# A change to a kernel

A Trainium2 kernel in Tile for eight cores. Each change is traced through the code before it is run; then its result is given, and at the end why.

## The inputs

From the reference program:

~~~python
D_MODEL = 1024
BATCH = 1
SEQ = 4096
DEPTH = 1
N_MEM = 256
D_MIX = D_MODEL
D_GLA = D_MIX // 2
GLA_HEADS = 4
GLA_DK = (D_GLA // 2) // GLA_HEADS
GLA_DV = D_GLA // GLA_HEADS
GLA_RANK = 16
GLA_NORMALIZER = 16.0
CHUNK = 64
D_POOL = D_MIX // 4
POOL_WINDOWS = (2, 4, 8, 16)
POOL_GROUP = D_POOL // len(POOL_WINDOWS)
D_MEM = D_MIX - D_GLA - D_POOL
MEM_HEADS = 4
MEM_DH = D_MEM // MEM_HEADS
EPS = 1e-6
SPLIT_SIZES = (
    GLA_HEADS * GLA_DK,
    GLA_HEADS * GLA_DK,
    D_GLA,
    GLA_RANK,
    D_GLA,
    D_POOL,
    D_POOL,
    D_MEM,
    D_MEM,
)
D_IN = int(sum(SPLIT_SIZES))
SPLIT_IDX = [int(i) for i in np.cumsum(SPLIT_SIZES)[:-1]]
kernel_name = "hybrid_gla_pool_memxattn_block"
_drawn_inputs = setup_float32
def setup_float32(seed: int = 0) -> dict:
    key = jax.random.key(0)
    ks = jax.random.split(key, 14)
    f = jnp.float32
    return {
        "x": jax.random.normal(ks[0], (BATCH, SEQ, D_MODEL), f),
        "mem": jax.random.normal(ks[1], (BATCH, N_MEM, D_MODEL), f),
        "norm_g": 1.0 + 0.02 * jax.random.normal(ks[2], (D_MODEL,), f),
        "w_in": jax.random.normal(ks[3], (D_MODEL, D_IN), f) * D_MODEL ** -0.5,
        "w_gk_up": jax.random.normal(ks[4], (GLA_RANK, GLA_HEADS * GLA_DK), f) * GLA_RANK ** -0.5,
        "b_gk": 0.01 * jax.random.normal(ks[5], (GLA_HEADS * GLA_DK,), f),
        "gla_norm_g": 1.0 + 0.02 * jax.random.normal(ks[6], (GLA_DV,), f),
        "pool_w": jax.random.normal(ks[7], (len(POOL_WINDOWS), POOL_GROUP, POOL_GROUP), f) * POOL_GROUP ** -0.5,
        "pool_scale": 1.0 + 0.02 * jax.random.normal(ks[8], (D_POOL,), f),
        "mem_norm_g": 1.0 + 0.02 * jax.random.normal(ks[9], (D_MODEL,), f),
        "w_mem_kv": jax.random.normal(ks[10], (D_MODEL, 2 * D_MEM), f) * D_MODEL ** -0.5,
        "w_out": jax.random.normal(ks[11], (D_MIX, D_MODEL), f) * D_MIX ** -0.5,
        "final_g": 1.0 + 0.02 * jax.random.normal(ks[12], (D_MODEL,), f),
    }
def setup_float32(seed=0):
    import zlib
    import numpy as np
    out = dict(_drawn_inputs(seed))
    spreads = {}
    factors = {'norm_g': 3.26,
     'b_gk': 52.401,
     'gla_norm_g': 194.51,
     'pool_scale': 110.64,
     'mem_norm_g': 63.144,
     'final_g': 24.219}
    for name, (base, spread) in spreads.items():
        noise = np.random.default_rng([zlib.crc32(name.encode()), seed]).standard_normal(out[name].shape)
        drawn = base * np.exp(spread * noise) if base else spread * noise
        out[name] = __import__('jax').numpy.asarray(drawn.astype(out[name].dtype))
    for name, factor in factors.items():
        out[name] = (out[name] * factor).astype(out[name].dtype)
    return out
def setup_inputs():
    return {k: jnp.asarray(v).astype(jnp.bfloat16) for k, v in setup_float32(0).items()}
~~~

## The kernel

This version passes the check below. Lines that stand in the diff are not repeated here, as marked.

~~~python
import contextlib
import numpy as np
import ml_dtypes
import concourse.bass as bass
import concourse.libnrt as libnrt
from concourse import mybir
from concourse.libnrt import PhysicalAddress, get_dma_mask_from_physical
BF = mybir.dt.bfloat16
F32 = mybir.dt.float32
AF = mybir.ActivationFunctionType
OP = mybir.AluOpType
AX = mybir.AxisListType
ET = mybir.EngineType
NT = 4
KO = 8
# ... lines 16 to 23 stand in the diff
    )
def _mask(arm, src, dst):
    return get_dma_mask_from_physical(_phys(arm, src), _phys(arm, dst))
def _popc(m):
    return bin(m).count("1")
def _send(cc, arm, dst, src, sem, me, to):
    pa = PhysicalAddress.from_phys(_phys(arm, to), node_id=arm.node_id_4)
    cc.remote_dma(
        dst, src, remote_sem=sem, pid=pa.pnc, routing_id=pa.rid,
# ... lines 33 to 38 stand in the diff
    mem = ins["mem"].rearrange("b m d -> (b m) d")
    out = outs[0].rearrange("b t d -> (b t) d")
# ... lines 41 to 47 stand in the diff
        for pr in range(2):
            for half in range(2):
                w = WINDOWS[2 * pr + half]
                for t in range(16):
                    n = min(t + 1, w) if r == 0 else w
                    cnt[r, half * 64:(half + 1) * 64, pr * 16 + t] = 1.0 / n
    cnt_dram = nc.inline_tensor(cnt.reshape(8 * 128, 32), name="counts_f")
    winv = np.zeros((128, 2), np.float32)
    for pr in range(2):
        for half in range(2):
            winv[half * 64:(half + 1) * 64, pr] = 1.0 / WINDOWS[2 * pr + half]
    winv_dram = nc.inline_tensor(winv, name="winv_f")
    with contextlib.ExitStack() as st:
        cst = st.enter_context(tc.sbuf_pool(name="cst", bufs=1))
        wk = st.enter_context(tc.sbuf_pool(name="wk", bufs=2))
        early = contextlib.ExitStack()
        er = early.enter_context(tc.sbuf_pool(name="er", bufs=1))
        ps = st.enter_context(tc.psum_pool(name="ps", bufs=6))
        ptr = st.enter_context(tc.psum_pool(name="ptr", bufs=2))
        def mm():
            return ps.tile([128, 512], F32, name="mm", tag="mm")
# ... lines 69 to 111 stand in the diff
        winv_t = cst.tile([128, 2], F32, name="winv")
        D(out=winv_t[:], in_=winv_dram[:, :])
        cnt_t = cst.tile([128, 2, 16], F32, name="cnt")
        pid = nc.sync.partition_id()
        D(out=cnt_t[:].rearrange("p a b -> p (a b)"), in_=cnt_dram[bass.ds(pid * 128, 128), :])
        wo = cst.tile([128, KO, 1024], BF, name="wo")
        D(out=wo[:, 4:8], in_=w_out[:, 4:8])
# ... lines 119 to 201 stand in the diff
            cc_ = m[:].rearrange("p (c t) -> p c t", c=NT)
            V.tensor_tensor(cc_, cum[:], cum[:, :, 63:64].to_broadcast([128, 4, 128]), OP.subtract)
            eq = cst.tile([128, 4, 128], F32, name=f"eq{g}")
            ek = er.tile([128, 4, 128], F32, name=f"ek{g}")
            S.activation(ek[:], cc_, AF.Exp, scale=-1.0 / 16.0)
# ... lines 207 to 284 stand in the diff
                                       Eq[g][hs].rearrange("p c t -> p (c t)"), OP.mult, OP.mult)
        def scores(c):
            p = mm()
            for g in range(2):
# ... lines 289 to 315 stand in the diff
        def gate_chunk(hf, i, w, c0):
            p = feat(w, c0, 256, 256 * hf)
# ... lines 318 to 330 stand in the diff
                p = feat(wqm, 128 * g, 256, 256 * hf)
                qm[hf, g] = wk.tile([128, 256], BF, name="qm", tag=f"qm{g}")
                S.copy(qm[hf, g][:], p[:, 0:256])
        Pt = {}
        def att_scores(t):
            hf, lo = t // 2, 128 * (t % 2)
            sp = []
            mx = wk.tile([128, 4], F32, name="mx", tag="mx")
            for g in range(2):
                p = mm()
                T.matmul(p[:], qm[hf, g][:, lo:lo + 128], kmpad[:, g].rearrange("p h m -> p (h m)"), start=True, stop=True)
                V.reduce_max(mx[:, 2 * g:2 * g + 2], p[:].rearrange("p (h m) -> p h m", h=2), axis=AX.X)
                sp.append(p)
            nmx = wk.tile([128, 4], F32, name="nmx", tag="nmx")
            V.tensor_scalar(nmx[:], mx[:], -0.125, None, OP.mult)
            P = wk.tile([128, 4, 256], BF, name="P", tag="P")
            sm = wk.tile([128, 4], F32, name="sm", tag="sm")
            for h in range(4):
                S.activation(P[:, h, :], sp[h // 2][:, 256 * (h % 2):256 * (h % 2) + 256], AF.Exp,
                             bias=nmx[:, h:h + 1], scale=0.125, accum_out=sm[:, h:h + 1])
            rs = wk.tile([128, 4], F32, name="rs", tag="rs")
            V.reciprocal(rs[:], sm[:])
            for h in range(4):
                V.tensor_scalar(P[:, h, :], P[:, h, :], rs[:, h:h + 1], 0.5, OP.mult, OP.mult)
            Pt[t] = P
        PTt = {}
        def att_T(t):
            P = Pt[t]
            p = tr()
            for h in range(4):
                for mc in range(2):
                    T.transpose(p[:, 128 * (2 * h + mc):128 * (2 * h + mc) + 128], P[:, h, 128 * mc:128 * mc + 128], ident)
            PT = wk.tile([128, 8, 128], BF, name="PT", tag="PT")
            S.copy(PT[:].rearrange("p a t -> p (a t)"), p[:])
            PTt[t] = PT
        def att_out(t):
            hf, ls = t // 2, slice(128 * (t % 2), 128 * (t % 2) + 128)
            o = mm()
# ... lines 369 to 378 stand in the diff
            s2 = wk.tile([128, 1024], F32, name="s2", tag="yf")
            s4 = wk.tile([128, 1024], F32, name="s4", tag="yf")
            G.tensor_tensor(s2[:, 1:528], u[:, 1:528], u[:, 0:527], OP.add)
            if pr == 0:
                G.tensor_copy(s4[0:64, 16:528], s2[0:64, 16:528])
                G.tensor_tensor(s4[64:128, 16:528], s2[64:128, 16:528], s2[64:128, 14:526], OP.add)
            else:
                G.tensor_tensor(s4[:, 3:528], s2[:, 3:528], s2[:, 1:526], OP.add)
                G.tensor_tensor(s2[:, 7:528], s4[:, 7:528], s4[:, 3:524], OP.add)
                G.tensor_copy(s4[0:64, 16:528], s2[0:64, 16:528])
                G.tensor_tensor(s4[64:128, 16:528], s2[64:128, 16:528], s2[64:128, 8:520], OP.add)
            V.scalar_tensor_tensor(pooled[pr][:], s4[:, 16:528], winv_t[:, pr:pr + 1], u[:, 16:528], OP.mult, OP.subtract)
            tmp = wk.tile([128, 16], F32, name="ptmp", tag="ptmp")
            V.tensor_tensor(tmp[:], s4[:, 16:32], cnt_t[:, pr, :], OP.mult)
            V.tensor_tensor(pooled[pr][:, 0:16], tmp[:], u[:, 16:32], OP.subtract)
        def pool_out(hf):
            for pr in range(2):
                p = mm()
                T.matmul(p[:, 0:256], wpool[:, pr, :], pooled[pr][:, 256 * hf:256 * hf + 256], start=True, stop=True)
                V.scalar_tensor_tensor(mixT[hf][:, 4 + pr, :], p[:, 0:256], half[:, pr:pr + 1], gate[hf][:, 4 + pr, :],
                                       OP.mult, OP.mult)
        obs = {}
        def gla_o(t):
            ts_ = slice(128 * t, 128 * t + 128)
            o = mm()
            for h in range(4):
                g = h // 2
                hs = slice(128 * h, 128 * h + 128)
                T.matmul(o[:, hs], sT[t][:, h, :], v[t][:, hs], start=True, stop=False)
                T.matmul(o[:, hs], qpad[:, g, h % 2, ts_], Sp[g][t][:], start=False, stop=True)
            so = wk.tile([128, 4], F32, name="so", tag="so")
            junk = wk.tile([128, 1024], BF, name="junk", tag="junk", bufs=1)
            for h in range(4):
                S.activation(junk[:, 0:128], o[:, 128 * h:128 * h + 128], AF.Square, scale=128 ** -0.5, accum_out=so[:, h:h + 1])
            r = rstd_of(so[:], 4, "o")
            ob = wk.tile([128, 4, 128], BF, name="ob", tag="ob")
            V.tensor_tensor(ob[:], o[:].rearrange("p (h d) -> p h d", h=4), r[:].unsqueeze(2).to_broadcast([128, 4, 128]), OP.mult)
            obs[t] = ob
        def gla_T(t):
            hf, ls = t // 2, slice(128 * (t % 2), 128 * (t % 2) + 128)
            p = tr()
            for h in range(4):
                T.transpose(p[:, 128 * h:128 * h + 128], obs[t][:, h, :], ident)
            V.scalar_tensor_tensor(mixT[hf][:, 0:4, ls], p[:, 0:512].rearrange("p (h t) -> p h t", h=4), half[:, 2:3],
                                   gate[hf][:, 0:4, ls], OP.mult, OP.mult)
        out_v = out.rearrange("(r t p) d -> t r p d", t=NT, p=128)
# ... lines 425 to 442 stand in the diff
                    _send(cc, arm, land[t][:, rk - 1, :], y[:], cc.sems[t], rk, 0)
                else:
                    if t == 0:
                        cc.wait_entry_barrier(synchronizes=[l[:] for l in land])
                    nc.sync.dma_start(out=out_v[t, 0], in_=y[:])
# ... lines 448 to 517 stand in the diff
            gla_T(3)
            finish(cc, 3)
~~~

## The check

Each version is built for the chip and then run in the instruction-level simulator with its race detector on. The run must end, and the outputs must be finite and agree with the reference within bounds. A version can fail by a data race, a semaphore race, a deadlock, NaN or inf, wrong values, a read of memory that it has not written, or a refusal by the build. The simulator fills memory that was never written with NaN and refuses most reads of bytes that still belong to an earlier tile. Tile gives a tile its slot at its first write; tiles of one tag take their slots in the order in which the code first writes them, while other ready work may be reordered; a deadlock over slots is found when the kernel is built.

## Change 1, to the kernel above

~~~diff
--- before.py
+++ after.py
@@ -16,8 +16,10 @@
 EPS = 1e-6
 WINDOWS = (2, 4, 8, 16)
 GROUPS = [list(range(8))]
+WARM = (10, 2, 2)
 def input_shard_spec():
-    return {"x": (None, ("core_a", "core_b", "hbm"), None)}
+    rows = (None, ("core_a", "core_b", "hbm"), None)
+    return {"x": rows, "mem": rows}
 def _phys(arm, rank):
     return libnrt.logical_to_physical_core_id(
         arm.logical - arm.logical % 8 + rank, arm.node_id_4, trn_type="TRN2"
@@ -33,6 +35,9 @@
         dma_engine_mask=_mask(arm, me, to),
     )
 def kernel(tc, ins, outs):
+    with tc.manual_schedule(engines={ET.PE, ET.Activation, ET.DVE, ET.Pool, ET.SP}):
+        _body(tc, ins, outs)
+def _body(tc, ins, outs):
     nc = tc.nc
     V, S, G, T = nc.vector, nc.scalar, nc.gpsimd, nc.tensor
     x = ins["x"].rearrange("b t d -> (b t) d")
@@ -41,7 +46,7 @@
     w_in = ins["w_in"].rearrange("(ko p) n -> p ko n", p=128)
     w_kv = ins["w_mem_kv"].rearrange("(ko p) n -> p ko n", p=128)
     w_out = ins["w_out"].rearrange("(ko p) n -> p ko n", p=128)
-    c_np = np.concatenate([np.eye(128), np.triu(np.ones((128, 128)))], axis=1)
+    c_np = np.concatenate([np.eye(128), np.triu(np.ones((128, 128))), np.tile(np.eye(32), (4, 1))], axis=1)
     c_dram = nc.inline_tensor(c_np.astype(ml_dtypes.bfloat16), name="consts_bf")
     cnt = np.zeros((8, 128, 32), np.float32)
     for r in range(8):
@@ -69,43 +74,45 @@
         def tr():
             return ptr.tile([128, 1024], BF, name="tr", tag="tr")
         D = nc.sync.dma_start
+        rowsA = er.tile([8, 128], BF, name="rowsA")
+        S.dma_start(out=rowsA[:], in_=ins["norm_g"].rearrange("(k p) -> k p", p=128))
         S.preload_act_table_set("natural_log_exp_and_others")
-        consts = cst.tile([128, 256], BF, name="consts")
+        consts = cst.tile([128, 288], BF, name="consts")
         xs = [cst.tile([128, 1024], BF, name=f"x{t}") for t in range(NT)]
-        rows = er.tile([22, 128], BF, name="rows")
-        V.memset(rows[:], 0.0)
+        wvl = er.tile([128, KO, 544], BF, name="wvl")
+        D(out=xs[0][:], in_=x[0:128, :])
         D(out=consts[:], in_=c_dram[:, :])
-        D(out=xs[0][:], in_=x[0:128, :])
         D(out=xs[1][:], in_=x[128:256, :])
-        for o_, nm, n in ((0, "norm_g", 8), (8, "mem_norm_g", 8), (16, "b_gk", 2), (18, "pool_scale", 2), (20, "gla_norm_g", 1)):
-            D(out=rows[o_:o_ + n, :], in_=ins[nm].rearrange("(k p) -> k p", p=128))
-        for t in range(2, NT):
-            D(out=xs[t][:], in_=x[128 * t:128 * t + 128, :])
-        ident = consts[:, 0:128]
-        wA = er.tile([128, KO, 800], BF, name="wA")
-        D(out=wA[:, 0:4], in_=w_in[:, 0:4, 256:1056])
-        D(out=wA[:, 4:8], in_=w_in[:, 4:8, 256:1056])
+        D(out=wvl[:, 0:4], in_=w_in[:, 0:4, 512:1056])
+        D(out=xs[2][:], in_=x[256:384, :])
+        D(out=wvl[:, 4:8], in_=w_in[:, 4:8, 512:1056])
+        D(out=xs[3][:], in_=x[384:512, :])
+        wz = er.tile([128, 512], BF, name="wz")
+        V.memset(wz[:].bitcast(F32), 0.0)
+        rowsB = er.tile([14, 128], BF, name="rowsB")
+        V.memset(rowsB[:], 0.0)
         wup = er.tile([128, 256], BF, name="wup")
-        V.memset(wup[:], 0.0)
+        V.memset(wup[:].bitcast(F32), 0.0)
+        wpool = cst.tile([128, 2, 128], BF, name="wpool")
+        V.memset(wpool[:].rearrange("p a b -> p (a b)").bitcast(F32), 0.0)
         for j in range(4):
             D(out=wup[32 * j:32 * j + 16, :], in_=ins["w_gk_up"][:, :])
+        for o_, nm, n in ((0, "mem_norm_g", 8), (8, "b_gk", 2), (10, "pool_scale", 2), (12, "gla_norm_g", 1)):
+            D(out=rowsB[o_:o_ + n, :], in_=ins[nm].rearrange("(k p) -> k p", p=128))
+        mt = er.tile([32, 1024], BF, name="mt")
+        D(out=mt[:], in_=mem[:, :])
+        wqk = er.tile([128, KO, 512], BF, name="wqk")
+        D(out=wqk[:], in_=w_in[:, :, 0:512])
+        wkv = er.tile([128, KO, 512], BF, name="wkv")
+        D(out=wkv[:], in_=w_kv[:, :, :])
         wu = er.tile([128, KO, 256], BF, name="wu")
         D(out=wu[:], in_=w_in[:, :, 1552:1808])
-        wq = er.tile([128, KO, 256], BF, name="wq")
-        D(out=wq[:], in_=w_in[:, :, 0:256])
-        ms_ = [er.tile([128, 1024], BF, name=f"mem{t}") for t in range(2)]
-        for t in range(2):
-            D(out=ms_[t][:], in_=mem[128 * t:128 * t + 128, :])
-        wkv = er.tile([128, KO, 512], BF, name="wkv")
-        D(out=wkv[:], in_=w_kv[:, :, :])
         wqm = cst.tile([128, KO, 512], BF, name="wqm")
         D(out=wqm[:], in_=w_in[:, :, 2064:2576])
         wg = cst.tile([128, KO, 512], BF, name="wg")
         D(out=wg[:], in_=w_in[:, :, 1040:1552])
         wgp = cst.tile([128, KO, 256], BF, name="wgp")
         D(out=wgp[:], in_=w_in[:, :, 1808:2064])
-        wpool = cst.tile([128, 2, 128], BF, name="wpool")
-        V.memset(wpool[:], 0.0)
         for g in range(4):
             h = g % 2
             D(out=wpool[64 * h:64 * h + 64, g // 2, 64 * h:64 * h + 64], in_=ins["pool_w"][g])
@@ -119,83 +126,132 @@
         D(out=wo[:, 0:4], in_=w_out[:, 0:4])
         fg = cst.tile([128, 1024], BF, name="fg")
         D(out=fg[:], in_=ins["final_g"][:].partition_broadcast(128))
+        ident = consts[:, 0:128]
+        stack = consts[:, 256:288]
+        def zero(eng, ap):
+            eng.memset(ap.bitcast(F32), 0.0)
         mhalf = cst.tile([128, 4], F32, name="mhalf")
         G.memset(mhalf[:], -0.5)
         ones = er.tile([128, 4, 128], BF, name="ones")
         G.memset(ones[:], 1.0)
         G.memset(ones[:, :, 0:1], 0.0)
-        cols_ps = tr()
-        T.transpose(cols_ps[:, 0:22], rows[:], ident[0:22, 0:22])
-        cols = cst.tile([128, 21], F32, name="cols")
-        V.tensor_copy(cols[:], cols_ps[:, 0:21])
-        half = cst.tile([128, 3], F32, name="half")
-        V.tensor_scalar(half[:], cols[:, 18:21], 0.5, None, OP.mult)
+        lland = cst.tile([128, 7, 260], BF, name="lland")
+        zero(G, lland[:].rearrange("p a b -> p (a b)"))
+        hland = cst.tile([128, 2, 16], BF, name="hland")
+        zero(G, hland[:].rearrange("p a b -> p (a b)"))
+        qpad = cst.tile([128, 2, 2, 512], BF, name="qpad")
+        zero(G, qpad[:].rearrange("p a b c -> p (a b c)"))
+        kpad = er.tile([128, 8, 384], BF, name="kpad")
+        zero(V, kpad[:].rearrange("p a b -> p (a b)"))
+        sT = [cst.tile([128, 4, 128], BF, name=f"sT{c}") for c in range(NT)]
+        for c in range(NT):
+            zero(V, sT[c][:].rearrange("p a b -> p (a b)"))
+        kmpad = cst.tile([128, 2, 2, 256], BF, name="kmpad")
+        vmpad = cst.tile([128, 4, 384], BF, name="vmpad")
+        def warm(n):
+            p = mm()
+            for _ in range(n):
+                T.matmul(p[:], wz[:, 0:128], wz[:], start=True, stop=True)
+        warm(WARM[0])
+        colsA_ps = tr()
+        T.transpose(colsA_ps[:, 0:8], rowsA[:], ident[0:8, 0:8])
+        cols = cst.tile([128, 8], F32, name="cols")
+        V.tensor_copy(cols[:], colsA_ps[:, 0:8])
         def rstd_of(ss, n, tag):
+            p = ss.shape[0]
             a = wk.tile([128, n], F32, name="rsa" + tag, tag="rsa" + tag)
-            V.tensor_scalar(a[:], ss, EPS, None, OP.add)
+            G.tensor_scalar(a[0:p], ss, EPS, None, OP.add)
             r = wk.tile([128, n], F32, name="rsr" + tag, tag="rsr" + tag)
-            G.tensor_tensor(r[:], a[:], mhalf[:, 0:n], OP.pow)
+            G.tensor_tensor(r[0:p], a[0:p], mhalf[0:p, 0:n], OP.pow)
             return r
-        def norm_T(src, dstT, tok, gcols):
+        def norm(src, n):
             junk = wk.tile([128, 1024], BF, name="junk", tag="junk", bufs=1)
             ss = wk.tile([128, 1], F32, name="ssx", tag="ssx")
-            S.activation(junk[:], src[:], AF.Square, scale=1.0 / 32.0, accum_out=ss[:])
-            r = rstd_of(ss[:], 1, "x")
+            S.activation(junk[0:n, :], src[:], AF.Square, scale=1.0 / 32.0, accum_out=ss[0:n])
+            return rstd_of(ss[0:n], 1, "x")
+        def normalised(src, r, n):
             xn = er.tile([128, 1024], BF, name="xn", tag="xn", bufs=2)
-            V.tensor_scalar(xn[:], src[:], r[:], None, OP.mult)
+            V.tensor_scalar(xn[0:n, :], src[:], r[0:n], None, OP.mult)
+            return xn
+        def transposed(xn, n):
             p = tr()
             for k in range(KO):
-                T.transpose(p[:, 128 * k:128 * k + 128], xn[:, 128 * k:128 * k + 128], ident)
-            V.tensor_tensor(
-                dstT[:, :, tok], p[:].rearrange("p (k t) -> p k t", k=KO),
-                gcols.unsqueeze(2).to_broadcast([128, KO, 128]), OP.mult,
-            )
-        xT = cst.tile([128, KO, 512], BF, name="xT")
-        for t in range(NT):
-            norm_T(xs[t], xT, slice(128 * t, 128 * t + 128), cols[:, 0:8])
-        def zero(ap):
-            G.memset(ap.bitcast(F32), 0.0)
-        kpad = [er.tile([128, 2, 384], BF, name=f"kpad{c}") for c in range(NT)]
-        for c in range(NT):
-            zero(kpad[c][:].rearrange("p a b -> p (a b)"))
-        lland = cst.tile([128, 7, 260], BF, name="lland")
-        zero(lland[:].rearrange("p a b -> p (a b)"))
-        hland = cst.tile([128, 2, 16], BF, name="hland")
-        zero(hland[:].rearrange("p a b -> p (a b)"))
-        qpad = cst.tile([128, 2, 2, 512], BF, name="qpad")
-        zero(qpad[:].rearrange("p a b c -> p (a b c)"))
-        sT = [cst.tile([128, 4, 128], BF, name=f"sT{c}") for c in range(NT)]
-        for c in range(NT):
-            zero(sT[c][:].rearrange("p a b -> p (a b)"))
-        kmpad = cst.tile([128, 2, 2, 256], BF, name="kmpad")
-        zero(kmpad[:].rearrange("p a b c -> p (a b c)"))
-        vmpad = cst.tile([128, 2, 2, 384], BF, name="vmpad")
-        zero(vmpad[:].rearrange("p a b c -> p (a b c)"))
+                T.transpose(p[:, n * k:n * k + n], xn[0:n, 128 * k:128 * k + 128], ident[0:n, 0:n])
+            return p
+        def times_g(dst, p, n, g):
+            V.tensor_tensor(dst, p[:, 0:KO * n].rearrange("p (k t) -> p k t", k=KO),
+                            g.unsqueeze(2).to_broadcast([128, KO, n]), OP.mult)
         def feat(w, c0, n=512, t0=0):
             p = mm()
             for k in range(KO):
                 T.matmul(p[:, 0:n], w[:, k, c0:c0 + 128], xT[:, k, t0:t0 + n], start=k == 0, stop=k == KO - 1)
             return p
+        xT = cst.tile([128, KO, 512], BF, name="xT")
+        v = [cst.tile([128, 512], BF, name=f"v{t}") for t in range(NT)]
+        def v_proj(t):
+            p = mm()
+            for k in range(KO):
+                T.matmul(p[:], xT[:, k, 128 * t:128 * t + 128], wvl[:, k, 0:512], start=k == 0, stop=k == KO - 1)
+            S.copy(v[t][:], p[:])
+        def x_out(t, p):
+            times_g(xT[:, :, 128 * t:128 * t + 128], p, 128, cols[:])
+        r = [norm(xs[0], 128), norm(xs[1], 128)]
+        xn = [normalised(xs[0], r[0], 128), normalised(xs[1], r[1], 128)]
+        p0 = transposed(xn[0], 128)
+        x_out(0, p0)
+        warm(WARM[1])
+        p1 = transposed(xn[1], 128)
+        r += [norm(xs[2], 128), norm(xs[3], 128)]
+        xn.append(normalised(xs[2], r[2], 128))
+        x_out(1, p1)
+        warm(WARM[2])
+        p2 = transposed(xn[2], 128)
+        v_proj(0)
+        xn.append(normalised(xs[3], r[3], 128))
+        x_out(2, p2)
+        p3 = transposed(xn[3], 128)
+        v_proj(1)
+        x_out(3, p3)
+        zero(G, kmpad[:].rearrange("p a b c -> p (a b c)"))
+        zero(G, vmpad[:].rearrange("p a b -> p (a b)"))
         lr_ps = mm()
         for i in range(2):
             for j in range(4):
-                T.matmul(lr_ps[32 * j:32 * j + 32, :], wA[:, 4 * i + j, 768:800], xT[:, 4 * i + j, :],
+                T.matmul(lr_ps[32 * j:32 * j + 32, :], wvl[:, 4 * i + j, 512:544], xT[:, 4 * i + j, :],
                          start=i == 0, stop=i == 1, tile_position=(0, 32 * j))
         lr = er.tile([128, 512], BF, name="lr")
         V.tensor_copy(lr[:], lr_ps[:])
-        Eq, Ek, Em, El = [], [], [], []
+        colsB_ps = tr()
+        T.transpose(colsB_ps[:, 0:14], rowsB[:], ident[0:14, 0:14])
+        colsB = cst.tile([128, 13], F32, name="colsB")
+        V.tensor_copy(colsB[:], colsB_ps[:, 0:13])
+        half = cst.tile([128, 3], F32, name="half")
+        V.tensor_scalar(half[:], colsB[:, 10:13], 0.5, None, OP.mult)
+        v_proj(2)
+        Eq, Ek, Em, El, zs = [], [], [], [], []
         Bt = cst.tile([128, 2], F32, name="Bt")
+        sp, mn, cum = [], [], []
         for g in range(2):
             z = mm()
             T.matmul(z[:], wup[:, 128 * g:128 * g + 128], lr[:], start=True, stop=True)
-            bg = cols[:, 16 + g:17 + g]
-            a = er.tile([128, 512], F32, name="gka", tag="gka")
+            bg = colsB[:, 8 + g:9 + g]
+            a = er.tile([128, 512], F32, name=f"gka{g}")
             S.activation(a[:], z[:], AF.Abs, bias=bg)
             S.activation(a[:], a[:], AF.Exp, scale=-1.0)
             S.activation(a[:], a[:], AF.Ln, bias=1.0)
-            m = er.tile([128, 512], F32, name="gkm", tag="gkm")
+            m = er.tile([128, 512], F32, name="gkm", tag="gkm", bufs=2)
             V.tensor_scalar(m[:], z[:], bg, 0.0, OP.add, OP.min)
-            V.tensor_tensor(m[:], m[:], a[:], OP.subtract)
+            sp.append(a)
+            mn.append(m)
+        v_proj(3)
+        rm = norm(mt, 32)
+        S.preload_act_table_set("exp_and_others")
+        mn_ = normalised(mt, rm, 32)
+        pm = transposed(mn_, 32)
+        mT = er.tile([128, KO, 32], BF, name="mT")
+        for g in range(2):
+            m = mn[g]
+            V.tensor_tensor(m[:], m[:], sp[g][:], OP.subtract)
             cum = er.tile([128, 4, 128], F32, name="cum", tag="cum")
             V.tensor_tensor_scan(cum[:].rearrange("p c t -> p (c t)"), ones[:].rearrange("p c t -> p (c t)"),
                                  m[:], 0.0, OP.mult, OP.add)
@@ -207,78 +263,90 @@
             S.activation(eq[:], cc_, AF.Exp, scale=1.0 / 16.0)
             em = cst.tile([128, 4], F32, name=f"em{g}")
             S.activation(em[:], cum[:, :, 63], AF.Exp, scale=1.0 / 16.0)
-            el = cst.tile([128, 4], F32, name=f"el{g}")
-            V.tensor_tensor(el[:], em[:], eq[:, :, 127], OP.mult)
             V.reduce_sum(Bt[:, g:g + 1], cum[:, :, 127], axis=AX.X)
-            Eq.append(eq); Ek.append(ek); Em.append(em); El.append(el)
-        v = [cst.tile([128, 512], BF, name=f"v{t}") for t in range(NT)]
-        for t in range(NT):
-            p = mm()
-            for k in range(KO):
-                T.matmul(p[:], xT[:, k, 128 * t:128 * t + 128], wA[:, k, 256:768], start=k == 0, stop=k == KO - 1)
-            S.copy(v[t][:], p[:])
+            Eq.append(eq); Ek.append(ek); Em.append(em)
+            if g == 0:
+                times_g(mT[:], pm, 32, colsB[:, 0:8])
+        k_ps = [feat(wqk, 256)]
+        kv_ps = mm()
+        for i in range(2):
+            for j in range(4):
+                T.matmul(kv_ps[32 * j:32 * j + 32, :], mT[:, 4 * i + j, :], wkv[:, 4 * i + j, :],
+                         start=i == 0, stop=i == 1, tile_position=(0, 32 * j))
+        kvs = er.tile([128, 512], BF, name="kvs")
+        S.copy(kvs[:], kv_ps[:])
+        k_ps.append(feat(wqk, 384))
+        kvT_ps = mm()
+        for j in range(4):
+            T.matmul(kvT_ps[:, 32 * j:32 * j + 32], kvs[:, 128 * j:128 * j + 128], stack, start=True, stop=True)
+        kvT = cst.tile([128, 128], BF, name="kvT")
+        S.copy(kvT[:], kvT_ps[:, 0:128])
+        kvall = cst.tile([128, 8, 128], BF, name="kvall")
+        with tc.collective(replica_groups=GROUPS, shared_outs=[kvall[:]], sems=1, stream="mem") as cc:
+            cc.remote_dma_broadcast_einops(kvall[:], kvT[:], remote_sem=cc.sems[0], repeat="R p f -> S p R f")
+            cc.wait_inc(cc.sems[0], 16, acquire=[kvall[:]])
         kd = [er.tile([128, 512], BF, name=f"kd{g}") for g in range(2)]
         for g in range(2):
-            p = feat(wA, 128 * g)
-            V.tensor_tensor(kd[g][:], p[:], Ek[g][:].rearrange("p c t -> p (c t)"), OP.mult)
+            V.tensor_tensor(kd[g][:], k_ps[g][:], Ek[g][:].rearrange("p c t -> p (c t)"), OP.mult)
+        for g in range(2):
+            el = cst.tile([128, 4], F32, name=f"el{g}")
+            V.tensor_tensor(el[:], Em[g][:], Eq[g][:, :, 127], OP.mult)
+            El.append(el)
         uT = [cst.tile([128, 16 + 512], F32, name=f"uT{g}") for g in range(2)]
         hsend = cst.tile([128, 2, 16], BF, name="hsend")
         def u_proj(g):
             p = feat(wu, 128 * g)
             S.copy(uT[g][:, 16:528], p[:])
             V.tensor_copy(hsend[:, g, :], p[:, 496:512])
+        u_proj(0)
+        p = tr()
+        for c in range(NT):
+            for g in range(2):
+                T.transpose(p[:, 128 * (2 * c + g):128 * (2 * c + g) + 128], kd[g][:, 128 * c:128 * c + 128], ident)
+        for i in range(2):
+            S.copy(kpad[:, 4 * i:4 * i + 4].rearrange("p a (h d) -> p a h d", h=2)[:, :, :, 0:64],
+                   p[:, 512 * i:512 * i + 512].rearrange("p (a h d) -> p a h d", a=4, h=2))
+        u_proj(1)
         A = [[None] * NT for _ in range(2)]
-        def local_state(c):
-            p = tr()
-            for g in range(2):
-                T.transpose(p[:, 128 * g:128 * g + 128], kd[g][:, 128 * c:128 * c + 128], ident)
-            S.copy(kpad[c][:].rearrange("p g (h d) -> p g h d", h=2)[:, :, :, 0:64],
-                   p[:, 0:256].rearrange("p (g h d) -> p g h d", g=2, h=2))
-        def local_state2(c):
+        for c in range(NT):
             s = mm()
             for g in range(2):
                 for h in range(2):
-                    T.matmul(s[:, 128 * g:128 * g + 128], kpad[c][:, g, 128 * h:128 * h + 128],
+                    T.matmul(s[:, 128 * g:128 * g + 128], kpad[:, 2 * c + g, 128 * h:128 * h + 128],
                              v[c][:, 128 * (2 * g + h):128 * (2 * g + h) + 128], start=h == 0, stop=h == 1)
                 A[g][c] = cst.tile([128, 128], F32, name=f"A{g}{c}")
                 S.activation(A[g][c][:], s[:, 128 * g:128 * g + 128], AF.Copy, scale=Eq[g][:, c, 127:128])
-        for c in range(NT):
-            local_state(c)
-        u_proj(0)
-        for c in range(NT):
-            local_state2(c)
-        u_proj(1)
         lsend = cst.tile([128, 260], BF, name="lsend")
-        for g in range(2):
-            cur = A[g][0]
-            for c in range(1, NT):
+        V.tensor_copy(lsend[:, 256:258], Bt[:])
+        V.tensor_tensor(lsend[:, 258:260], Bt[:], lsend[:, 256:258], OP.subtract)
+        cur = [A[0][0], A[1][0]]
+        for c in range(1, NT):
+            for g in range(2):
                 if c < NT - 1:
                     nxt = wk.tile([128, 128], F32, name="Ls", tag=f"Ls{g}")
                     dst = nxt[:]
                 else:
                     dst = lsend[:, 128 * g:128 * g + 128]
-                V.scalar_tensor_tensor(dst, cur[:], El[g][:, c:c + 1], A[g][c][:], OP.mult, OP.add)
-                cur = nxt
-        V.tensor_copy(lsend[:, 256:258], Bt[:])
-        V.tensor_tensor(lsend[:, 258:260], Bt[:], lsend[:, 256:258], OP.subtract)
+                V.scalar_tensor_tensor(dst, cur[g][:], El[g][:, c:c + 1], A[g][c][:], OP.mult, OP.add)
+                cur[g] = nxt
         with tc.collective(replica_groups=GROUPS, shared_outs=[lland[:], hland[:]], sems=2, stream="state") as cc:
             for arm in tc.SwitchCoreId([ET.Pool], n=128):
-                r = arm.logical % 8
-                if r == 7:
+                rk = arm.logical % 8
+                if rk == 7:
                     cc.wait_entry_barrier(synchronizes=[lland[:], hland[:]])
-                if r < 7:
+                if rk < 7:
                     _send(cc, arm, hland[:].rearrange("p a b -> p (a b)"), hsend[:].rearrange("p a b -> p (a b)"),
-                          cc.sems[1], r, r + 1)
-                for q in range(r + 1, 8):
-                    _send(cc, arm, lland[:, r, :], lsend[:], cc.sems[0], r, q)
-                if r > 0:
-                    cc.wait_inc(cc.sems[0], sum(_popc(_mask(arm, q, r)) for q in range(r)), acquire=[lland[:]])
-                    cc.wait_inc(cc.sems[1], _popc(_mask(arm, r - 1, r)), acquire=[hland[:]])
+                          cc.sems[1], rk, rk + 1)
+                for q in range(rk + 1, 8):
+                    _send(cc, arm, lland[:, rk, :], lsend[:], cc.sems[0], rk, q)
+                if rk > 0:
+                    cc.wait_inc(cc.sems[0], sum(_popc(_mask(arm, q, rk)) for q in range(rk)), acquire=[lland[:]])
+                    cc.wait_inc(cc.sems[1], _popc(_mask(arm, rk - 1, rk)), acquire=[hland[:]])
         tri = er.tile([128, 4, 128], mybir.dt.uint16, name="tri")
         for h in range(4):
             V.tensor_copy(tri[:, h, :], consts[:, 128:256])
         for g in range(2):
-            p = feat(wq, 128 * g)
+            p = feat(wqk, 128 * g)
             for h in range(2):
                 hs = slice(64 * h, 64 * h + 64)
                 V.scalar_tensor_tensor(qpad[hs, g, h, :], p[hs, :], 0.125,
@@ -289,27 +357,6 @@
                 T.matmul(p[:, 256 * g:256 * g + 256], kd[g][:, 128 * c:128 * c + 128],
                          qpad[:, g, :, 128 * c:128 * c + 128], start=True, stop=True)
             V.copy_predicated(sT[c][:], tri[:], p[:].rearrange("p (h t) -> p h t", h=4))
-        mT = er.tile([128, KO, 256], BF, name="mT")
-        for t in range(2):
-            norm_T(ms_[t], mT, slice(128 * t, 128 * t + 128), cols[:, 8:16])
-        for g in range(2):
-            p = mm()
-            for k in range(KO):
-                T.matmul(p[:, 0:256], wkv[:, k, 128 * g:128 * g + 128], mT[:, k, :], start=k == 0, stop=k == KO - 1)
-            for h in range(2):
-                hs = slice(64 * h, 64 * h + 64)
-                V.tensor_copy(kmpad[hs, g, h, :], p[hs, 0:256])
-        for mc in range(2):
-            p = mm()
-            for k in range(KO):
-                T.matmul(p[:, 0:256], mT[:, k, 128 * mc:128 * mc + 128], wkv[:, k, 256:512], start=k == 0, stop=k == KO - 1)
-            V.tensor_copy(vmpad[:, mc].rearrange("p g (h d) -> p g h d", h=2)[:, :, :, 0:64],
-                          p[:, 0:256].rearrange("p (g h d) -> p g h d", g=2, h=2))
-        for c in range(NT):
-            scores(c)
-        early.close()
-        lp = st.enter_context(tc.sbuf_pool(name="lp", bufs=1, reuse_waits="tile"))
-        land = [lp.tile([128, 7, 1024], BF, name=f"land{t}") for t in range(NT)]
         gate = [cst.tile([128, 8, 256], BF, name=f"gate{h}") for h in range(2)]
         mixT = [cst.tile([128, KO, 256], BF, name=f"mixT{h}") for h in range(2)]
         pooled = [cst.tile([128, 512], BF, name=f"pooled{pr}") for pr in range(2)]
@@ -318,13 +365,10 @@
             th = wk.tile([128, 256], F32, name="th", tag="th")
             S.activation(th[:], p[:, 0:256], AF.Tanh, scale=0.5)
             V.scalar_tensor_tensor(gate[hf][:, i, :], th[:], 1.0, p[:, 0:256], OP.add, OP.mult)
-        def gates(hf):
-            for i in range(2):
-                yield gate_chunk(hf, 6 + i, wqm, 256 + 128 * i)
-            for i in range(4):
-                yield gate_chunk(hf, i, wg, 128 * i)
-            for i in range(2):
-                yield gate_chunk(hf, 4 + i, wgp, 128 * i)
+        GATES = [(wg, 0), (wg, 128), (wg, 256), (wg, 384), (wgp, 0), (wgp, 128), (wqm, 256), (wqm, 384)]
+        def gates(hf, *idx):
+            for i in idx:
+                gate_chunk(hf, i, *GATES[i])
         qm = {}
         def q_mem(hf):
             for g in range(2):
@@ -369,10 +413,22 @@
             for g in range(2):
                 for i in range(4):
                     h, mc = i // 2, i % 2
-                    T.matmul(o[:, 128 * g:128 * g + 128], vmpad[:, mc, g, 128 * h:128 * h + 128],
+                    T.matmul(o[:, 128 * g:128 * g + 128], vmpad[:, 2 * mc + g, 128 * h:128 * h + 128],
                              PTt[t][:, 2 * (2 * g + h) + mc, :], start=i == 0, stop=i == 3)
             V.tensor_tensor(mixT[hf][:, 6:8, ls], o[:, 0:256].rearrange("p (g t) -> p g t", g=2),
                             gate[hf][:, 6:8, ls], OP.mult)
+        def mem_kv():
+            for g in range(2):
+                for h in range(2):
+                    hs = slice(64 * h, 64 * h + 64)
+                    V.tensor_copy(kmpad[hs, g, h, :].rearrange("p (r m) -> p r m", r=8), kvall[hs, :, 32 * g:32 * g + 32])
+            p = tr()
+            for mc in range(2):
+                for g in range(2):
+                    T.transpose(p[:, 128 * (2 * mc + g):128 * (2 * mc + g) + 128],
+                                kvall[:, 4 * mc:4 * mc + 4, 64 + 32 * g:96 + 32 * g], ident)
+            S.copy(vmpad[:].rearrange("p a (h d) -> p a h d", h=2)[:, :, :, 0:64],
+                   p[:, 0:512].rearrange("p (a h d) -> p a h d", a=4, h=2))
         def windows(pr):
             u = uT[pr]
             G.tensor_copy(u[:, 0:16], hland[:, pr, :])
@@ -425,18 +481,28 @@
         def finish(cc, t):
             hf, ls = t // 2, slice(128 * (t % 2), 128 * (t % 2) + 128)
             yf = wk.tile([128, 1024], F32, name="yf", tag="yf")
+            junk = wk.tile([128, 1024], BF, name="junk", tag="junk", bufs=1)
+            sy = wk.tile([128, 2], F32, name="sy", tag="sy")
+            y = wk.tile([128, 1024], BF, name="y", tag="y", bufs=3)
+            last = t == NT - 1
+            yg = wk.tile([128, 1024], F32, name="yg", tag="yf") if last else None
             for n in range(2):
                 ns = slice(512 * n, 512 * n + 512)
                 p = mm()
                 for i, k in enumerate((4, 5, 6, 7, 0, 1, 2, 3)):
                     T.matmul(p[:], mixT[hf][:, k, ls], wo[:, k, ns], start=i == 0, stop=i == KO - 1)
                 V.tensor_tensor(yf[:, ns], p[:], xs[t][:, ns], OP.add)
-            junk = wk.tile([128, 1024], BF, name="junk", tag="junk", bufs=1)
-            sy = wk.tile([128, 1], F32, name="sy", tag="sy")
-            S.activation(junk[:], yf[:], AF.Square, scale=1.0 / 32.0, accum_out=sy[:])
-            r = rstd_of(sy[:], 1, "y")
-            y = wk.tile([128, 1024], BF, name="y", tag="y", bufs=3)
-            V.scalar_tensor_tensor(y[:], yf[:], r[:], fg[:], OP.mult, OP.mult)
+                S.activation(junk[:, ns], yf[:, ns], AF.Square, scale=1.0 / 32.0, accum_out=sy[:, n:n + 1])
+                if last:
+                    V.tensor_tensor(yg[:, ns], yf[:, ns], fg[:, ns], OP.mult)
+            a = wk.tile([128, 1], F32, name="rsay", tag="rsay")
+            G.tensor_tensor(a[:], sy[:, 0:1], sy[:, 1:2], OP.add)
+            r = rstd_of(a[:], 1, "z")
+            if last:
+                S.activation(y[:, 0:384], yg[:, 0:384], AF.Copy, scale=r[:])
+                V.tensor_scalar(y[:, 384:1024], yg[:, 384:1024], r[:], None, OP.mult)
+            else:
+                V.scalar_tensor_tensor(y[:], yf[:], r[:], fg[:], OP.mult, OP.mult)
             for arm in tc.SwitchCoreId([ET.Pool, ET.SP], n=128):
                 rk = arm.logical % 8
                 if rk != 0:
@@ -448,70 +514,82 @@
                     cc.wait_inc(cc.sems[t], sum(_popc(_mask(arm, q, 0)) for q in range(1, 8)), acquire=[land[t][:]])
                     for q in range(1, 8):
                         nc.sync.dma_start(out=out_v[t, q], in_=land[t][:, q - 1, :])
-        q_mem(0)
-        att_scores(0)
-        f = gates(0)
-        next(f)
-        next(f)
-        att_scores(1)
-        next(f)
-        next(f)
-        att_T(0)
-        for pr in range(2):
-            windows(pr)
         Dr = cst.tile([128, 7, 2], F32, name="Dr")
-        V.tensor_tensor(Dr[:], lland[:, :, 256:258], lland[:, :, 258:260], OP.add)
-        S.activation(Dr[:], Dr[:], AF.Exp, scale=1.0 / 16.0)
         Sp = [[None] * NT for _ in range(2)]
         cur = [None, None]
-        for r in range(7):
-            for g in range(2):
-                L = lland[:, r, 128 * g:128 * g + 128]
-                nxt = wk.tile([128, 128], F32, name="Sin", tag=f"Sin{g}")
-                if r == 0:
-                    V.tensor_copy(nxt[:], L)
-                else:
-                    V.scalar_tensor_tensor(nxt[:], cur[g][:], Dr[:, r, g:g + 1], L, OP.mult, OP.add)
-                cur[g] = nxt
-        for c in range(NT):
-            for g in range(2):
-                Sp[g][c] = cst.tile([128, 128], BF, name=f"Sp{g}{c}")
-                S.activation(Sp[g][c][:], cur[g][:], AF.Copy, scale=Em[g][:, c:c + 1])
-                if c < NT - 1:
+        def horner(lo, hi):
+            if lo == 0:
+                V.tensor_tensor(Dr[:], lland[:, :, 256:258], lland[:, :, 258:260], OP.add)
+                S.activation(Dr[:], Dr[:], AF.Exp, scale=1.0 / 16.0)
+            for r in range(lo, hi):
+                for g in range(2):
+                    L = lland[:, r, 128 * g:128 * g + 128]
                     nxt = wk.tile([128, 128], F32, name="Sin", tag=f"Sin{g}")
-                    V.scalar_tensor_tensor(nxt[:], cur[g][:], El[g][:, c:c + 1], A[g][c][:], OP.mult, OP.add)
+                    if r == 0:
+                        V.tensor_copy(nxt[:], L)
+                    else:
+                        V.scalar_tensor_tensor(nxt[:], cur[g][:], Dr[:, r, g:g + 1], L, OP.mult, OP.add)
                     cur[g] = nxt
-        next(f)
+        def chunk_states():
+            for c in range(NT):
+                for g in range(2):
+                    Sp[g][c] = cst.tile([128, 128], BF, name=f"Sp{g}{c}")
+                    S.activation(Sp[g][c][:], cur[g][:], AF.Copy, scale=Em[g][:, c:c + 1])
+                    if c < NT - 1:
+                        nxt = wk.tile([128, 128], F32, name="Sin", tag=f"Sin{g}")
+                        V.scalar_tensor_tensor(nxt[:], cur[g][:], El[g][:, c:c + 1], A[g][c][:], OP.mult, OP.add)
+                        cur[g] = nxt
+        q_mem(0)
+        gates(0, 6)
+        scores(0)
+        scores(1)
+        mem_kv()
+        gates(0, 7)
+        att_scores(0)
+        scores(2)
+        scores(3)
+        early.close()
+        lp = st.enter_context(tc.sbuf_pool(name="lp", bufs=1, reuse_waits="tile"))
+        land = [lp.tile([128, 7, 1024], BF, name=f"land{t}") for t in range(NT)]
+        gates(0, 0)
+        att_scores(1)
+        horner(0, 7)
+        gates(0, 1)
+        att_T(0)
+        chunk_states()
+        gates(0, 2)
+        windows(0)
+        windows(1)
         att_out(0)
         att_T(1)
-        next(f)
+        gates(0, 3)
         att_out(1)
-        next(f)
-        next(f)
         gla_o(0)
+        gates(0, 4)
         gla_o(1)
+        gates(0, 5)
         pool_out(0)
-        f = gates(1)
+        gla_T(0)
         q_mem(1)
-        gla_T(0)
-        att_scores(2)
         with tc.collective(replica_groups=GROUPS, shared_outs=[l[:] for l in land], sems=4, stream="out") as cc:
             finish(cc, 0)
             gla_T(1)
+            att_scores(2)
+            gates(1, 6)
+            finish(cc, 1)
+            gates(1, 7)
             att_scores(3)
-            finish(cc, 1)
-            next(f)
-            next(f)
+            gates(1, 0)
             att_T(2)
-            next(f)
+            gates(1, 1)
             att_out(2)
             att_T(3)
+            gates(1, 2)
             gla_o(2)
-            next(f)
             att_out(3)
+            gates(1, 3)
             gla_o(3)
-            for _ in f:
-                pass
+            gates(1, 4, 5)
             pool_out(1)
             gla_T(2)
             finish(cc, 2)
~~~

### Trace

1. Hunks in order.
- `WARM`, the shard spec: `mem` becomes 32 rows per core.
- `kernel` wraps `_body` in `manual_schedule` for five engines.
- `c_np` grows to 288 columns, with `stack` at 256:288.
- Loads: `rowsA`, `rowsB`, `wvl`, `wqk`, `mt` replace `rows`, `wA`, `wq`, `ms_`.
- Zeroing moves; `norm`, `normalised`, `transposed`, `times_g`, `warm` replace `norm_T`.
- `gka` splits in two and `gkm` gets two buffers.
- Memory K/V becomes `kv_ps`, `kvT`, a broadcast into `kvall`, then `mem_kv`.
- `kpad` becomes one tile; the local state loop is interleaved over `g`.
- `finish` has a two-column `sy` and a split last `y`; the tail is reordered.

2. Weight indices. `wvl` holds columns 512:1056. V reads 0:512, which is 512:1024; the rank slice 512:544 is 1024:1056. The upper 16 rank columns meet rows of `wup` left zero by its memset. `feat(wqk, 256)` and `feat(wqk, 384)` are K, and `feat(wqk, 128 * g)` is Q. All match the split sizes.

3. Small vectors. `rowsA` is `[8, 128]`, transposed by `ident[0:8, 0:8]`. `rowsB` has rows 0-7 mem norm, 8-9 `b_gk`, 10-11 `pool_scale`, 12 `gla_norm_g`, 13 zero. Reads are `colsB[:, 8 + g]`, `10:13` and `0:8`, so the offsets agree. Transposes are 8 and 14 columns wide: even, as the Trainium skill's PSUM page requires of 2-byte transposes.

4. Can a fixed order deadlock on slots? For `xn` (2 slots), `xn[2]` needs `xn[0]`, whose reader `p0 = transposed(xn[0], 128)` comes earlier. `xn[3]` needs `xn[1]`, read by `p1`, also earlier. `mn_` takes `xn[2]`, read by `p2`. For `tr` (2 slots), `p1` is written after `colsA_ps` is copied, `p2` after `x_out(0, p0)`, `p3` after `x_out(1, p1)`. `pm` is read by `times_g` before the next `tr`. No cycle.

5. For `mm` (6 banks), the most held at once is around `k_ps`: K0, `kv_ps`, K1, `kvT_ps`, then the K reads. `warm` tiles have no reader; `wz` is memset by V before them. For `yf`, `windows` uses pairs; in `finish(3)`, `yf` and `yg` take the two slots, whose last reader is finish 2's `V.scalar_tensor_tensor`, already issued. `P`: tile 2 reuses tile 0, read by `att_T(0)`. `ob`: tile 2 follows `gla_T(0)`. Each wait points backwards in the code.

6. Memory projection. `kv_ps[32j:32j+32]` accumulates k = j, then 4+j, with start on i = 0. The four groups are in different quadrants, which the PSUM page calls independent. `kvs` is `[128, 512]`. `stack` is four identities, so each `kvT` block sums the four quadrants: output column 32j+m is feature block j, row m. Blocks 0-1 are K, 2-3 V.

7. Does `mem_kv` index these correctly? K reads `kvall[hs, :, 32*g:32*g+32]`, 8 by 32 into 256 columns, on the same partitions. V reads columns `64+32*g`, ranks `4*mc:4*mc+4`, 128 memory rows per transpose. `att_T` splits P at 128·mc, so K and V row order agree. `vmpad` data lands at 0:64 and 192:256; slices at 128h find zeros in the other half. `kmpad` and `vmpad` are zeroed by G before these writes. The transpose input has free dims 4 by 32 with a step; the Trainium skill does not say such an operand is illegal.

8. Mem collective. Every rank sends and then does `cc.wait_inc(cc.sems[0], 16, acquire=[kvall[:]])`. `kvall` has no earlier writer and its readers follow the acquire. How many increments each sender makes is set inside the broadcast helper, not in the printed lines. Pool's order is the same on all ranks: mem send, mem wait, then state sends (none on rank 7), then state wait (none on rank 0). In each of these two collectives, no rank waits for the others' data before its own sends.

9. Local state. `kpad[:, 2c+g]` matches the transposes at `128*(2c+g)`; 8 blocks fill 1024 bf16 columns, one bank. V zeroes it before S copies. Loop c = 1: `Ls0`, `Ls1` written; c = 2: second slots; c = 3: `dst` is `lsend`. The stale `nxt` stored in `cur` at c = 3 is never read, since `cur` is reset to `[None, None]`.

10. Tail dependencies. `att_out(0)` needs gates 6, 7; both issued. `gla_T(0)` needs 0-3 and `pool_out(0)` needs 4, 5; issued. Second half: 6, 7 precede `att_out(2)`, 0-3 precede `gla_T(2)`, and 4, 5 precede `pool_out(1)`. All four `scores` precede `early.close()`. `finish(1)` follows `gla_T(1)` and `att_out(1)`.

11. `finish`. Two squares with scale 1/32 fill `sy`'s two columns; G adds them and `rstd_of` adds EPS. On the last tile, `yg` holds yf·fg and S and V write disjoint columns 0:384 and 384:1024. Arithmetic equals the old form. Pool operands are all SBUF.

12. Space, per partition, bytes, small tiles rounded to 32. `cst` is about 113,850, `wk` about 35,850, `er` about 64,500: 214,200 in all, against about 208 KiB. Is this a refusal? It adds tiles that are not all live together. `gate[1]` (4,096), `mixT` (8,192), `pooled`, `Sp`, and in `wk` `PT`, `yf`, `y`, `ob`, `Sin` are first written after `early.close()`, and a tile takes its slot at its first write. Before the close the sum is well under the limit. After it, `land` (57,344) replaces `er`: 207,040, which fits. A builder that reserved whole pools would be about 1.2 KiB over; that stays the main doubt.

13. Weighing. No misindexed read, missing writer or circular wait was found. The riskiest new access is the read of `kvall` after remote writes, closed by `cc.wait_inc(cc.sems[0], 16, acquire=[kvall[:]])`. The space total and that unseen count are the residual risks. The forecast is a pass, with a build refusal for space as the likeliest alternative.

Verdict before the run: it passes the check (chance of passing: 66 in 100).

### Result

The version was refused by the build.

~~~text
AssertionError: matmul: the stationary operand (lhsT) lowers to [[1024, 128], [128, 4], [1, 32]], which must be a [K, M] pattern with exactly one free dimension (got 3 dims including the partition dim); slice or rearrange lhsT so its free dims merge (the compiler back end: "RHS AP can only have one free dimension")
~~~

## Trying a fix

The stationary operand in the message is the input of `T.transpose` in `mem_kv`. `kvall` is `[128, 8, 128]`, so a partition row is 1024 elements. `kvall[:, 4*mc:4*mc+4, 64+32*g:96+32*g]` takes 4 ranks at step 128 and 32 adjacent columns. The step 128 exceeds the run 32, so the free dims cannot merge. Step 7 saw them but accepted them. The change's `mem_kv` set this off. A repair must give each stationary load one free dim and keep memory row 32*j+m of a half on that output partition. Selecting one rank does so: `[128, 32]` against `ident`, written at partition 32*j, in the form `kv_ps` uses. This needs no SBUF staging tile while space is tight. The other printed new stationary operands have a single free dim.

~~~diff
--- before.py
+++ after.py
@@ -423,9 +423,11 @@
                     hs = slice(64 * h, 64 * h + 64)
                     V.tensor_copy(kmpad[hs, g, h, :].rearrange("p (r m) -> p r m", r=8), kvall[hs, :, 32 * g:32 * g + 32])
-            p = tr()
+            p = mm()
             for mc in range(2):
                 for g in range(2):
-                    T.transpose(p[:, 128 * (2 * mc + g):128 * (2 * mc + g) + 128],
-                                kvall[:, 4 * mc:4 * mc + 4, 64 + 32 * g:96 + 32 * g], ident)
+                    for j in range(4):
+                        T.matmul(p[32 * j:32 * j + 32, 128 * (2 * mc + g):128 * (2 * mc + g) + 128],
+                                 kvall[:, 4 * mc + j, 64 + 32 * g:96 + 32 * g], ident,
+                                 start=True, stop=True, tile_position=(0, 32 * j))
             S.copy(vmpad[:].rearrange("p a (h d) -> p a h d", h=2)[:, :, :, 0:64],
                    p[:, 0:512].rearrange("p (a h d) -> p a h d", a=4, h=2))
~~~

Each of the 16 products selects values exactly, and together they fill four quadrants by 512 fp32 columns, one `mm` bank. Every group starts and stops in one matmul, so cleared bits lose no sum. The bank is read by the next `S.copy`, and earlier `mm` readers are already issued, so no slot cycle appears. The remaining doubt is what the refusal hid: the space total, the broadcast's count and the reordered tail. Chance of passing: 72 in 100.

The patched version was refused by the build.

~~~text
ValueError: Not enough space for pool "er" with 63 kb per partition, max_allocated=0 in MemoryType.SB. There was 61.65625 kb per partition left
Pool allocated at kernel.py:69
~~~

### A second try, on top of the first

The operand refusal is gone; a space fault it hid now shows. The first patch added no SBUF. Recounting `er`, with `rowsA` and `rowsB` padded to 256 bytes each, gives 64,512 bytes: the message's 63 kb. It leaves 61.65625 kb, 63,136 bytes, so 1,376 are missing. Whole pools are reserved, so step 12's first-write argument fails. The change raises `er` by 768 bytes, `wz` and `kvs` included, and adds 2,304 to `cst` with `kvall` and `kvT`. A repair must free 1,376 bytes without a new circular wait. `wz`, `lr` and `kvs` are each `[128, 512]` bf16, live in turn: `warm` reads `wz` last before `lr` is written, and the two `z` matmuls read `lr` before `kvs` is written. One tag saves 2,048 bytes.

~~~diff
--- before.py
+++ after.py
@@ -88,5 +88,5 @@
         D(out=wvl[:, 4:8], in_=w_in[:, 4:8, 512:1056])
         D(out=xs[3][:], in_=x[384:512, :])
-        wz = er.tile([128, 512], BF, name="wz")
+        wz = er.tile([128, 512], BF, name="wz", tag="lr")
         V.memset(wz[:].bitcast(F32), 0.0)
         rowsB = er.tile([14, 128], BF, name="rowsB")
@@ -220,5 +220,5 @@
                 T.matmul(lr_ps[32 * j:32 * j + 32, :], wvl[:, 4 * i + j, 512:544], xT[:, 4 * i + j, :],
                          start=i == 0, stop=i == 1, tile_position=(0, 32 * j))
-        lr = er.tile([128, 512], BF, name="lr")
+        lr = er.tile([128, 512], BF, name="lr", tag="lr")
         V.tensor_copy(lr[:], lr_ps[:])
         colsB_ps = tr()
@@ -274,5 +274,5 @@
                 T.matmul(kv_ps[32 * j:32 * j + 32, :], mT[:, 4 * i + j, :], wkv[:, 4 * i + j, :],
                          start=i == 0, stop=i == 1, tile_position=(0, 32 * j))
-        kvs = er.tile([128, 512], BF, name="kvs")
+        kvs = er.tile([128, 512], BF, name="kvs", tag="lr")
         S.copy(kvs[:], kv_ps[:])
         k_ps.append(feat(wqk, 384))
~~~

`er` falls to 62,464 bytes, or 61 kb, which leaves 672 bytes spare; `land` needs 57,344 and fits in the same place after the close. Each new slot wait points to TensorE reads issued earlier in the code, so the fixed order gains no cycle. The remaining risks are faults that the refusal hid: ordering around the broadcast, a race in the reordered tail, or values. Chance of passing: 77 in 100.

The patched version passed the check.

The run confirms both patches together; nothing ran on a chip. They cure the fault for the check: each stationary operand has one free dim and `er` fits. The 16 products replace four transposes. The shared slot adds no real order among `wz`, `lr` and `kvs`: the matmuls that fill `lr_ps` stand behind the last `warm` on TensorE, and those that fill `kv_ps` stand behind the two that read `lr`. `ek` could instead share with `gka`. "padded to 256 bytes each" is false: 128 bf16 elements already take 256 bytes.

## Why change 1 failed

Two rules decide the case, and both come from the build's messages. Outside the DoubleRow modes, a stationary operand must be a [K, M] pattern with exactly one free dimension; two free dims of more than one element merge only where the outer step equals the inner step times the inner count. Before the change, V came from `mT[:, k, 128 * mc:128 * mc + 128]` and was never transposed, so no such operand was built.

The second fault is space. A pool is laid out at its full size, every tag at all its buffers, and `er` must fit beside `cst` and `wk` whole, whichever of their tiles are first written after `early.close()`. Before the change, `er` and `cst` were both smaller, and the total fitted.

On a chip. The build refuses this version, so no program exists and nothing reaches a chip.

The trace in hindsight. Step 7 stood on the exact operand, noted its free dims "4 by 32 with a step", and accepted them because it knew of no rule against them. Every other transpose in the printed code takes a plain run of columns, such as `P[:, h, 128 * mc:128 * mc + 128]`. That contrast marked this operand as the riskiest new one, yet step 13 named the acquire on `kvall` instead.

Step 3 says too much with "requires": by the Trainium skill's PSUM page an odd count of 2-byte elements zeroes the half-word after the last one, which does harm only where that half-word is used. Step 5 gives both `yf` slots of `finish(3)` the same last reader. Only `yg` takes the slot of finish 2; `yf` takes that of finish 1. Both waits still point backwards.

Step 8 left the count open; each of 8 senders adds 2 in a repeat broadcast, so 16 is right. It also treated `wait_inc` as a place in Pool's order, but by default it executes nothing there and holds later accesses of `kvall`.

Step 12 had the decisive sum and argued it away. Its 214,200 bytes against about 208 KiB was nearly the shortfall that the build then reported. The moment at which a tile takes its slot decides waits and deadlocks, not the size of the pool, so "A builder that reserved whole pools" should have been the base case. With the total over the limit, the forecast of 66 was too high even without the operand.

To carry over. When a change feeds a slice of a three-dimensional tile to a transpose or matmul as the stationary operand, write out its step and count pairs and check that the free dims merge into one. Then add up every pool that is open at once at its full size, whatever the order of first writes, and take a total over the limit as a refusal.
